# A change to a kernel

A Trainium2 kernel in raw Bass. Each change is traced through the code before it is run; then its result is given, and at the end why.

## The inputs

From the reference program:

~~~python
D_MODEL = 1024
BATCH = 1
SEQ = 512
DEPTH = 2
GRID_W = 64
CTX_LEN = 256
N_Q_HEADS = 8
N_KV_HEADS = 2
HEAD_DIM = 64
ATTN_WIDTH = N_Q_HEADS * HEAD_DIM
KV_WIDTH = N_KV_HEADS * HEAD_DIM
Q_BLOCK = 128
ROPE_THETA = 10000.0
POOL_WINDOWS = (2, 4, 8, 16)
N_POOL_GROUPS = 4
POOL_GROUP_DIM = 128
POOL_WIDTH = N_POOL_GROUPS * POOL_GROUP_DIM
MIX_IN_WIDTH = ATTN_WIDTH + 2 * KV_WIDTH + POOL_WIDTH
MIX_OUT_WIDTH = ATTN_WIDTH + POOL_WIDTH
CONV_WIDTH = D_MODEL
CONV_K = 3
N_EXPERTS = 16
EXPERT_FF = 1024
CAPACITY_FACTOR = 2
NORM_EPS = 1e-6
DEEPNORM_ALPHA = (2 * DEPTH) ** 0.25
DEEPNORM_BETA = (8 * DEPTH) ** -0.25
LRU_WIDTH = D_MODEL // 2
LRU_BLOCKS = 8
LRU_BLOCK = LRU_WIDTH // LRU_BLOCKS
CONV_WIDTH_2 = 4
LRU_C = 8.0
RET_HEADS = 8
RET_DIM = 64
RET_WIDTH = RET_HEADS * RET_DIM
RET_CHUNK = 128
RET_THETA = 10000.0
AB_IN = 2 * LRU_WIDTH + 4 * RET_WIDTH
AB_OUT = LRU_WIDTH + RET_WIDTH
NSA_HEADS = 16
NSA_KV_GROUPS = 4
NSA_HEAD_DIM = 64
CMP_LEN = 32
SLC_LEN = 64
def setup_inputs(seed=0):
    out = dict(first_inputs(seed))
    for name, value in second_inputs(seed + 1).items():
        if name != "x":
            out[name + "_2"] = value
    return out
def setup_inputs(seed=0):
    import zlib
    import numpy as np
    out = dict(_drawn_inputs(seed))
    spreads = {}
    factors = {'ctx': 8.0,
     'c_ctx': 3.017,
     'b_mod': 5.708,
     'q_norm_g': 8.0,
     'k_norm_g': 8.0,
     'pool_scale': 8.0,
     'attn_norm_2': 5.291,
     'gate_a_b_2': 8.0,
     'gate_x_b_2': 8.0,
     'cmp_pe_k_2': 64.0,
     'cmp_pe_v_2': 64.0,
     'ffn_norm_2': 5.931,
     'final_norm_2': 32.632}
    for name, (base, spread) in spreads.items():
        noise = np.random.default_rng([zlib.crc32(name.encode()), seed]).standard_normal(out[name].shape)
        drawn = base * np.exp(spread * noise) if base else spread * noise
        out[name] = __import__('jax').numpy.asarray(drawn.astype(out[name].dtype))
    for name, factor in factors.items():
        out[name] = (out[name] * factor).astype(out[name].dtype)
    return out
~~~

## The kernel

This version passes the check below. Parts that the changes do not touch are left out, as marked.

~~~python
from contextlib import ExitStack
from itertools import islice
import numpy as np
import concourse.bass as bass
from concourse import mybir
F32 = mybir.dt.float32
F32R = mybir.dt.float32r
ALU = mybir.AluOpType
ACT = mybir.ActivationFunctionType
AX = mybir.AxisListType.X
P = 128
D = 1024
S = 512
NT = S // P
# ... lines 15 to 17 left out
E = 16
# ... lines 19 to 24 left out
N_CMP = (S - 32) // 16 + 1
HALF = 512
# ... lines 27 to 37 left out
class Lane:
# ... lines 39 to 43 left out
    def wait_ge(self, sem, value):
        if value > self.seen.get(sem.name, 0):
            self.seen[sem.name] = value
            self.eng.wait_ge(sem, value)
# ... lines 48 to 55 left out
        self.k.note(("end", stage, self.name), self.sem, self.n)
# ... lines 57 to 62 left out
        self.holder, self.turn = [None] * 8, {}
    def take(self, T, job, ring=(0, 8), n=1):
        lo, hi = ring
        at = -(-self.turn.get(ring, 0) // n) * n
        self.turn[ring] = at + n
        i = lo + at % (hi - lo)
        for b in range(i, i + n):
            if self.holder[b] is not None:
                freed = self.k.every("free", *self.holder[b])
                assert freed or self.k.counting, self.holder[b]
                for sem, value in freed:
                    T.wait_ge(sem, value)
            self.holder[b] = job
        self.place[job] = (i, n)
        return self.of(job)
    def of(self, job):
        i, n = self.place[job]
        return self.ap[:, i, :] if n == 1 else self.ap[:, i:i + n, :]
class Arena:
    def __init__(self, nc, offset, words):
        self.nc, self.offset, self.words, self.at, self.made = nc, offset, words, 0, 0
    def place(self, at, shape, dtype=F32):
# ... lines 85 to 148 left out
class Units:
    def __init__(self, k, plan):
        self.k, self.plan = k, plan
        self.n0 = k.n_units
# ... lines 153 to 158 left out
        for key, src, _ in self.plan:
# ... lines 160 to 163 left out
        key, src, take = self.plan[i]
# ... lines 165 to 168 left out
    def hi(self, A, i):
        view, hi, lo = self.views(i)
        A.wait_ge(*self.k.at("landed", self.plan[i][0]))
        A.wait_ge(*self.k.at("unit used", self.n0 + i - 2))
        act(A, hi, view, ACT.Copy, ("unit hi", self.n0 + i))
    def lo(self, V, i):
        view, hi, lo = self.views(i)
        key = self.plan[i][0]
        V.wait_ge(*self.k.at("landed", key))
        V.wait_ge(*self.k.at("unit hi", self.n0 + i))
        done = [("weights used", key)] if self.last_of[key] == i else []
        tt(V, lo, view, hi.bitcast(F32), ALU.subtract, ("unit split", self.n0 + i), *done)
    def ready(self, T, i):
        T.wait_ge(*self.k.at("unit split", self.n0 + i))
        return self.views(i)[1:]
def tt(V, out, a, b, op, *names):
    V.wait_ge(*V.last())
    V.eng.tensor_tensor(out, a, b, op).then_inc(*V.mark(*names))
# ... lines 187 to 192 left out
def stt(V, out, a, s, b, op0, op1, *names):
    V.wait_ge(*V.last())
    V.eng.scalar_tensor_tensor(out, a, s, b, op0, op1).then_inc(*V.mark(*names))
# ... lines 196 to 204 left out
def copy(V, out, in_, *names):
    V.wait_ge(*V.last())
    V.eng.tensor_copy(out, in_).then_inc(*V.mark(*names))
def act(A, out, in_, fn, *names, **kw):
    A.wait_ge(*A.last())
    A.eng.activation(out, in_, fn, **kw).then_inc(*A.mark(*names))
# ... lines 211 to 215 left out
def mm(T, out, lhsT, rhs, start, stop, *names):
    ins = T.eng.matmul(out, lhsT, rhs, start=start, stop=stop)
    if names:
        ins.then_inc(*T.mark(*names))
# ... lines 220 to 272 left out
        self.T, self.V, self.A, self.G, self.Y = (
            Lane(self, n, self.sem(f"{n}_done")) for n in ("pe", "dve", "act", "pool", "sync"))
        self.psum = Psum(self, ctx.enter_context(nc.psum_tensor("psum", [P, 8, HALF], F32))[:, :, :])
# ... lines 276 to 305 left out
    def at(self, *name):
        got = self.table.get(name)
        if got is None:
            assert self.counting or name[0] == "unit used" and name[1] < 0, name
            return self.T.sem, 0
        assert len(got) == 1, name
        return got[0]
# ... lines 313 to 318 left out
        if key not in self.load_sems:
# ... lines 320 to 338 left out
def chunk_units(name, w, c0, c1, n0, n1):
    plan = []
    for p0 in range(c0, c1, 8):
        p1 = min(p0 + 8, c1)
# ... lines 343 to 350 left out
def feature_bank(k, T, units, i, j, x, job, last, ring=(0, 8), chunk=None):
    hi, lo = units.ready(T, i)
    s = slice(j * P, (j + 1) * P)
    bank = k.psum.take(T, job, ring)
# ... lines 355 to 361 left out
def feature_pe(k, T, units, x, job, chunk=None):
    at = 0
# ... lines 364 to 368 left out
def token_pe(k, T, units, tiles, job, width, total, ring=(0, 8), between=None):
# ... lines 370 to 372 left out
        hi, lo = units.ready(T, i)
# ... lines 374 to 400 left out
    def act(self, A):
        k, m = self.k, self.mods[0]
        A.wait_ge(*k.at("cond zero"))
        A.wait_ge(*k.at("loaded", "cond"))
        for i in range(2):
            act(A, m["cond"][:, :, i], m["raw"][:, i, :], ACT.Silu, ("cond", i))
class Modulation(Nothing):
# ... lines 408 to 411 left out
        self.key = ("mod", layer)
        self.steps = self.HALVES
    def pool(self, G):
        d, cols = self.k.dram, self.m["bias_cols"]
# ... lines 416 to 421 left out
    def products(self, T, j, ring=None):
# ... lines 423 to 426 left out
        bank = k.psum.take(T, (*self.key, j), ring or self.ring)
# ... lines 428 to 434 left out
    def sums(self, T, i, ring=None):
# ... lines 436 to 438 left out
        bank = k.psum.take(T, (*self.key, "sum", i), ring or self.ring)
# ... lines 440 to 443 left out
    def part_out(self, lane, j, before=None):
# ... lines 445 to 453 left out
    def sum_out(self, V, i):
        k = self.k
        V.wait_ge(*k.at("full", *self.key, "sum", i))
        bank = k.psum.of((*self.key, "sum", i)).rearrange("p (n g r) -> p n r g", n=4, g=4)
        cols = self.m["cols"][:, 4 * i:4 * i + 4, :]
# ... lines 459 to 527 left out
def spread_pe(k, T, key, diag, ring=(0, 7)):
    for half in range(2):
        T.wait_ge(*k.at("diag", key))
        T.wait_ge(*k.at("ones"))
        bank = k.psum.take(T, (key, "spread", half), ring)
# ... lines 533 to 535 left out
class PostNorm(Nothing):
    alone, reader = False, None
    POOLED = NT - 2
    def __init__(self, k, key, gate_cols, gain_name, bias_name, layer):
        self.k, self.key, self.gate_cols, self.layer = k, key, gate_cols, layer
        self.names = gain_name, bias_name
        self.row, self.diag = k.arena(D), k.arena(NC, P)
# ... lines 543 to 559 left out
        job = (self.key, "out", t, half)
# ... lines 561 to 565 left out
    def z_of(self, t, half=None):
        z = self.z[:, t % self.z.shape[1], :]
        return z if half is None else z[:, half * HALF:(half + 1) * HALF]
    def stats(self, V, t):
        k = self.k
        b = t % self.mv.shape[1]
        if t >= self.z.shape[1]:
            V.wait_ge(*k.at("full", self.reader, "turn", t - self.z.shape[1], 1))
            V.wait_ge(*k.at(self.key, "norm", t - self.z.shape[1]))
        for half in range(2):
# ... lines 576 to 581 left out
    def finish(self, V, t):
        b = t % self.mv.shape[1]
        V.wait_ge(*self.k.at(self.key, "root", t))
        recip(V, self.r[:, b, :], self.r[:, b, :])
        stt(V, self.mv[:, b, 1:2], self.mv[:, b, 0:1], -1.0, self.r[:, b, :], ALU.mult, ALU.mult, (self.key, "shift", t))
    def gained(self, V, t):
        k = self.k
        V.wait_ge(*k.at(self.key, "norm", t))
        if t == 0:
            V.wait_ge(*k.at("loaded", f"{self.key}_gain"))
        tt(V, k.h[:, t, :], self.normed(t), self.gain, ALU.mult, (self.key, "gained", t))
        if t >= self.POOLED or self.alone:
            tt(V, k.h[:, t, :], k.h[:, t, :], self.bias, ALU.add, (self.key, "h", t))
    def normed(self, t):
        self.k.V.wait_ge(*self.k.at(self.reader, "h split", t))
# ... lines 597 to 601 left out
    def norm_act(self, A, t):
        b = t % self.mv.shape[1]
        self.root_act(A, t)
        A.wait_ge(*self.k.at(self.key, "shift", t))
        self.normal(A, t, self.r[:, b, :], self.mv[:, b, 1:2])
# ... lines 607 to 609 left out
    def normal(self, A, t, scale, bias):
        act(A, self.k.h[:, t, :], self.z_of(t), ACT.Identity, (self.key, "norm", t), scale=scale, bias=bias)
    def norm_pool(self, G, t):
        k = self.k
        if t < self.POOLED:
            G.wait_ge(*k.at(self.key, "gained", t))
# ... lines 616 to 622 stand in the diff
        self.k, self.key, self.layer = k, key, layer
        self.names = gain_name, bias_name
        self.gain, self.bias, self.z = memory.gain, memory.bias, memory.z
        self.st, self.mv, self.r = memory.st, memory.mv, memory.r
    def combine(self, V, t, half):
        job = (self.key, "out", t, half)
        V.wait_ge(*self.k.at("full", *job))
        return self.k.psum.of(job)
# ... lines 631 to 645 stand in the diff
            job = (self.key, "out", t, half)
            names = [("free", *job)] + ([(self.key, "norm", t)] if half else [])
            act(A, self.z_of(t, half), self.k.psum.of(job), ACT.Identity, *names, scale=scale, bias=bias)
def project_out_sync(k, Y, key, w):
    for half in range(2):
        k.ring.load(Y, (key, half), rows(w, 0, NC, half * HALF, (half + 1) * HALF))
def project_out_tile(k, T, key, xT, t, ring=(0, 7), halves=(0, 1)):
    for half in halves:
        T.wait_ge(*k.at("landed", (key, half)))
        w = k.ring.pieces[(key, half)]
        job = (key, "out", t, half)
        bank = k.psum.take(T, job, ring)
# ... lines 658 to 662 left out
class MixerOut(Nothing):
    def __init__(self, k, key, before, m, w, xT, gain, bias, layer, heads=False, rest=None):
        self.k, self.key, self.before, self.w, self.xT, self.heads = k, key, before, w, xT, heads
        self.norm = PostNorm(k, key, m["cols"][:, 16:24, 0], gain, bias, layer)
        self.next = None
        self.rest = rest
    def sync(self, Y):
# ... lines 670 to 673 left out
        own = self.w[0:HALF].rearrange("(i g d) n -> i d g n", i=2, g=4)
        for half in range(2):
# ... lines 676 to 704 left out
    def act(self, A):
        self.k.fence(A, self.before)
        self.norm.spread(A, 0)
        for t in range(NT - 1):
            self.norm.norm_act(A, t)
            self.next.split_act(A, t)
            for q in range(2):
                self.next.turned_out(A, t, q)
            self.next.part_out(A, t)
        for q in range(2):
            self.next.turned_out(A, NT - 1, q)
        self.norm.root_act(A, NT - 1)
        A.end(self.key)
        self.next.exp_act(A)
        self.norm.normal_act(A, NT - 1)
        self.next.split_act(A, NT - 1)
# ... lines 721 to 752 left out
def rotate(V, x0, x1, out0, out1, cos, sin, tmp, shape, read=(), done=()):
    n, heads, half = shape
# ... lines 755 to 772 left out
class AttnInputs(Nothing):
    KEY = "attn in"
    KV, FILL, TURN, Q = (0, 3), (2, 4), (0, 2), (4, 8)
    NK = (CTX + S) // P
    PAD = 16
    def __init__(self, k, m, first, cat):
        self.k, self.m, self.first = k, m, first
# ... lines 780 to 789 left out
        self.half = k.arena.place(cat + 6 * S, (2, HALF))
        first.parts = self.inv
# ... lines 792 to 870 left out
        for i, (n0, n1) in enumerate(((0, 4), (4, self.NK))):
# ... lines 872 to 890 left out
        for half in range(2):
# ... lines 892 to 913 left out
        for i, (n0, n1) in enumerate(((0, 4), (4, self.NK))):
# ... lines 915 to 929 left out
        at = 0 if what == "k" else 16 + 16 * what[1]
        return self.st[:, at:at + n]
    def root(self, A, what, n):
        s = self.stat(what, n)
        A.wait_ge(*self.k.at("mean square", what))
        act(A, s, s, ACT.Sqrt, ("root", what))
    def dve(self, V):
        k, m, f = self.k, self.m, self.first
        cols = m["cols"]
        for i in range(2):
            self.kv_units.lo(V, i)
        for half in range(2):
# ... lines 942 to 957 left out
        V.wait_ge(*k.at("root", "k"))
# ... lines 959 to 974 left out
        for h in range(2):
            st = self.stat(("q", h), 16)
            V.wait_ge(*k.at("root", ("q", h)))
# ... lines 978 to 994 left out
    def turn(self, V, x, t0, tiles, heads, *names):
# ... lines 996 to 1001 left out
class Attention(Nothing):
# ... lines 1003 to 1009 left out
        k.arena.at = inputs.heads_end
# ... lines 1011 to 1020 left out
    def pool(self, G):
# ... lines 1022 to 1027 left out
        for g in range(4):
# ... lines 1029 to 1035 left out
            means, own = x.dbl[:, (g + 1) % 2, 0:S], x.pad[:, g, PAD:PAD + S]
# ... lines 1037 to 1046 left out
        last = len(self.steps)
# ... lines 1048 to 1066 left out
        for i, bank, at, n0, n1 in ((0, 0, 0, 0, 512), (1, 1, 256, 0, 256), (1, 2, 0, 256, self.N), (0, 1, 0, 512, self.N)):
# ... lines 1068 to 1089 left out
        job = ("pt", n, i, k0)
# ... lines 1091 to 1101 left out
        for job in ((n, 0, 0), (n, 0, 4), (n, 1, 0)):
# ... lines 1103 to 1105 left out
        bank = k.psum.of(("values", g))
# ... lines 1107 to 1115 left out
    def act(self, A):
        k = self.k
        k.fence(A, AttnInputs.KEY)
        act(A, self.sum[:, self.BUFS - 1, 0:1], k.ones[:, 0:1], ACT.Exp)
        last = len(self.steps)
        for n in range(last + 3):
            if 2 <= n < last + 2:
                self.turned(A, n - 2, 0, 0)
            if n < last:
                b = n % self.BUFS
                A.wait_ge(*k.at("max", n))
                if n >= self.BUFS:
                    A.wait_ge(*k.at("full", "pt", n - self.BUFS, 1, 0))
                for i in range(2):
                    act(A, self.prob[:, b, i, :], self.score_view(n)[:, i, :], ACT.Exp,
                        *([("exp", n), ("free", "scores", n)] if i else []),
                        bias=self.neg[:, b, i:i + 1], scale=1.0, accum_out=self.sum[:, b, i:i + 1])
            if self.last_of_group(n - 3):
                g = self.steps[n - 3][0]
                A.wait_ge(*k.at("full", "values", g))
                act(A, self.m["catT"][:, g, :], k.psum.of(("values", g)), ACT.Copy, ("free", "values", g))
            if (g := self.pool_step(n - 1)) is not None:
                A.wait_ge(*k.at("full", "p out", g))
                act(A, self.m["catT"][:, 4 + g, :], k.psum.of(("p out", g)), ACT.Copy, ("free", "p out", g),
                    scale=self.p_scale[:, g:g + 1])
            if 2 <= n < last + 2:
                self.turned(A, n - 2, 1, 0)
            self.filler.step_act(A, n)
        A.end(self.KEY)
# ... lines 1145 to 1147 left out
        last = len(self.steps)
# ... lines 1149 to 1160 left out
    def normalise(self, V, n):
        b = n % self.BUFS
        sm, pr = self.sum[:, b, :], self.prob[:, b]
# ... lines 1164 to 1167 left out
    for wait in ready:
        T.wait_ge(*wait)
    for c in range(NC):
        job = (key, "turn", c)
        bank = k.psum.take(T, job)
        for t in range(NT):
            tr(T, k, bank[:, t * P:(t + 1) * P], src[:, t, c * P:(c + 1) * P], *([("full", *job)] if t == NT - 1 else []))
class ShortConv(Nothing):
    KEY = "conv"
    def __init__(self, k, m, experts):
        self.k, self.m, self.experts, self.before = k, m, experts, experts.end_key
# ... lines 1179 to 1181 left out
        k.arena.at = experts.work_at
# ... lines 1183 to 1186 left out
        self.norm = experts.norm
        self.gain, self.bias, self.scale, self.shift = (k.arena.place(experts.cols_at + 8 * i, (NC,)) for i in range(4))
        w = k.dram["w_conv_in"]
        plans = [column_units(("conv_in", part), w, part * D, (part + 1) * D) for part in (1, 2, 0)]
        self.units = Units(k, [u for three in zip(*plans) for u in three])
        k.arena.at = top
# ... lines 1193 to 1198 left out
    def pe(self, T):
        k = self.k
        banks = []
        for t in range(NT):
            T.wait_ge(*k.at(self.before, "norm", t))
            for c in range(2 * t + 2):
                first = t if c < 2 * t else 0
# ... lines 1206 to 1215 left out
    def act(self, A):
        k = self.k
        A.wait_ge(*k.at("end", self.before, "pe"))
        self.units.hi(A, 0)
        A.wait_ge(*k.at("conv scales"))
        for c in range(0, NC, 2):
            A.wait_ge(*k.at("conv shifted", c))
            act(A, self.uT[0][:, c, :], self.tmp[:, c % 4, :], ACT.Copy, ("conv u hi", c))
            A.wait_ge(*k.at("full", self.KEY, "turn", c + 1))
            if c >= 4:
                A.wait_ge(*k.at("conv u", c - 3))
            act(A, self.tmp[:, (c + 1) % 4, :], k.psum.of((self.KEY, "turn", c + 1)), ACT.Identity,
                ("free", self.KEY, "turn", c + 1), ("conv shifted", c + 1), scale=self.scale[:, c + 1:c + 2], bias=self.shift[:, c + 1:c + 2])
            A.wait_ge(*k.at("conv shifted", c + 1))
            act(A, self.uT[0][:, c + 1, :], self.tmp[:, (c + 1) % 4, :], ACT.Copy, ("conv u hi", c + 1))
        for n in range(len(self.units)):
            if n + 1 < len(self.units):
                self.units.hi(A, n + 1)
            if n % 3 == 2:
                for j in range(2):
                    i = 2 * (n // 3) + j
                    A.wait_ge(*k.at("full", "conv", "c", i))
                    if i >= 2:
                        A.wait_ge(*k.at("free", "conv", "x", i - 2))
                    act(A, self.c_sb[:, j, :], k.psum.of(("conv", "c", i)), ACT.Copy, ("free", "conv", "c", i))
        A.end(self.KEY)
    def scales(self, V):
        k, cols = self.k, self.m["cols"]
# ... lines 1244 to 1251 left out
    def shifted(self, V, c):
        k = self.k
        V.wait_ge(*k.at("full", self.KEY, "turn", c))
# ... lines 1255 to 1280 left out
    def gate(self, V, i):
# ... lines 1282 to 1286 left out
        ts(V, y, z[:, b, 0:S], self.taps[:, 0, i:i + 1], None, ALU.mult, None)
        stt(V, y, z[:, b, 1:S + 1], self.taps[:, 1, i:i + 1], y, ALU.mult, ALU.add)
        stt(V, y, z[:, b, 2:S + 2], self.taps[:, 2, i:i + 1], y, ALU.mult, ALU.add)
# ... lines 1290 to 1296 stand in the diff
    ROUTING = (0, 3)
    def __init__(self, k, layer, m, before, rest=None):
        self.k, self.layer, self.before, self.rest = k, layer, before, rest
        self.key = ("experts", layer)
        self.end_key = f"scatter{layer}"
        cols = m["cols"]
        self.shift, self.scale, self.gate_cols = cols[:, 24:32, 0], cols[:, 32:40, 0], cols[:, 40:48, 0]
        place, at = k.arena.place, k.arena.at
        self.xeT = place(at, (E // 2, NC, P))
        self.high = place(at, (E // 2, NC, P), F32R)
# ... lines 1307 to 1311 left out
        self.aff, self.rank, self.slot_gate, self.mx, self.best = (
            place(small, (NT, E)), place(small + 64, (NT, E)), place(small + 128, (E,)), place(small + 144, (NT,)),
            place(small + 152, (8,)))
# ... lines 1315 to 1319 left out
        self.slotsT = place(parts, (8, S), F32R)
        onehot = parts + 2 * NT * D
# ... lines 1322 to 1324 left out
        self.pick, self.part, self.shifted, self.logits = (
            place(w + 448, (E,)), place(w + 464, (2, P)), place(w + 720, (NT, E)), place(w + 784, (NT, E)))
# ... lines 1327 to 1330 left out
        self.onehot = [place(onehot + g * NT * HALF, (NT, HALF), F32R) for g in range(2)]
# ... lines 1332 to 1340 left out
        self.row = place(work + 4 * D, (D,))
        assert self.cols_at + 4 * NC <= k.arena.words
        self.norm = SumNorm(k, self.end_key, self, "ln_ffn_g", "ln_ffn_b", layer)
        self.after = self.source = None
    def low_of(self, pair):
        return self.low[min(pair // 2, 2)][:, pair % 2 if pair < 4 else pair - 4, :]
    def order(self):
        jobs = [(t, half) for t in range(NT) for half in range(2)]
        for e in range(E):
            yield "up", e
            if e == 1:
                yield "flip", 0
                yield "rows", 1
                yield "gates", (0, 0)
                yield "turned", 1
            if e == 2:
                yield "gates", (0, 1)
            if e in (3, 5):
                yield "rows", (e + 1) // 2
                yield "gates", (0, (e + 1) // 2)
# ... lines 1361 to 1366 stand in the diff
                yield "flip", e
            if e in (7, 8):
                yield from (("slots", t) for t in (2 * e - 14, 2 * e - 13))
            if e == 8:
                yield from (("gates", (1, pr)) for pr in range(4))
            if 9 <= e <= 12:
# ... lines 1373 to 1381 stand in the diff
        T.wait_ge(*k.at(self.before, "sum", t, q))
        job = (key, "turn", t, q)
        bank = k.psum.take(T, job, (0, 7))
# ... lines 1385 to 1402 left out
        k, key = self.k, self.key
        bank = k.psum.take(T, (key, "rows"), (7, 8))
# ... lines 1405 to 1407 left out
        k, key = self.k, self.key
# ... lines 1409 to 1412 left out
    def logits_pe(self, T, t):
        k, key = self.k, self.key
        T.wait_ge(*k.at(key, "router"))
        for q in range(2):
            T.wait_ge(*k.at("free", key, "turn", t, q))
        bank = k.psum.take(T, (key, "part", t), (0, 7))
# ... lines 1419 to 1424 left out
        k, key = self.k, self.key
# ... lines 1426 to 1430 left out
        k, key = self.k, self.key
        T.wait_ge(*k.at(key, "pick"))
        T.wait_ge(*k.at("free", key, "part", t))
        bank = k.psum.take(T, (key, "logits", t), (0, 7))
        mm(T, bank[:, 0:E], self.part[:, t % 2, :], self.pick, True, True, ("full", key, "logits", t))
    def logits_dve(self, V, t):
        k, key = self.k, self.key
# ... lines 1438 to 1441 left out
        k, key = self.k, self.key
        if t >= 2:
            lane.wait_ge(*k.at("full", key, "part", t - 2))
        job = (key, "turn", t, q)
# ... lines 1446 to 1454 left out
    def pool_row(self, G, t):
        k, key = self.k, self.key
        hi = self.h_parts[0][:, t, :]
        G.wait_ge(*k.at(key, "h hi", t))
        G.wait_ge(*G.last())
        G.eng.tensor_tensor(self.h_parts[1][:, t, :], k.h[:, t, :], hi.bitcast(F32), ALU.subtract).then_inc(
# ... lines 1461 to 1498 left out
    def pe(self, T):
        k, key = self.k, self.key
        T.wait_ge(*k.at(key, "aff"))
        bank = k.psum.take(T, (key, "affT"), self.ROUTING)
# ... lines 1503 to 1528 left out
    def act(self, A):
        k, key = self.k, self.key
        A.wait_ge(*k.at("full", self.before, "out", NT - 1, 1))
        for c in range(NC):
            act(A, self.diag[:, c, :], k.ident, ACT.Copy, *([("diag", self.end_key)] if c == NC - 1 else []),
                scale=self.gate_cols[:, c:c + 1])
        if self.rest:
            self.rest.rest_act(A)
        for half in range(2):
            A.wait_ge(*k.at("full", self.end_key, "spread", half))
            act(A, self.row[:, half * HALF:(half + 1) * HALF], k.psum.of((self.end_key, "spread", half)), ACT.Copy,
                ("free", self.end_key, "spread", half))
        self.rows_act(A, 0)
# ... lines 1542 to 1559 stand in the diff
            after.chunks_act(A)
            after.units.hi(A, 1)
        A.end(self.end_key)
    def nothing(self, lane, e):
        pass
    def dve(self, V):
        k, key = self.k, self.key
        mx, aff = self.mx, self.aff
# ... lines 1568 to 1599 left out
        for t in range(NT):
            self.is_slot(V, 0, t, 2, E // 2)
        for t in range(NT):
            self.is_slot(V, 1, t, 0, E // 2)
        for what, e in self.order():
            {"slots": self.slots_dve, "up": self.up_dve, "down": self.down_dve, "gates": self.gates_dve, "rows": self.rows_dve, "turned": self.turned_dve,
             "gather": self.gather_dve, "back": self.back_dve}.get(what, self.nothing)(V, e)
        after = self.after
        self.norm.norms_dve(V, after)
        if after:
# ... lines 1610 to 1616 stand in the diff
    def pool(self, G):
        k = self.k
        G.wait_ge(*k.at(self.end_key, "back", 0, NT - 1, 1))
        if self.conv:
            self.conv.load_norm(G)
        G.wait_ge(*k.at(self.end_key, "back", 1, NT - 1, 1))
        self.norm.pool_loads(G)
        if self.after:
            k.loads(G, "norm_gains", k.norm_gains)
# ... lines 1626 to 1631 stand in the diff
           self.k.slot_ids.unsqueeze(1).to_broadcast([P, e1 - e0, CAP]),
           self.rank[:, t, 8 * g + e0:8 * g + e1].unsqueeze(2).to_broadcast([P, e1 - e0, CAP]), ALU.is_equal,
           (self.key, "onehot", g, t, e0))
    def rows_pe(self, T, p):
        k, key = self.k, self.key
        own = slice(p * P, (p + 1) * P)
        for half in range(2):
            job = (key, "rows", p, half)
            bank = k.psum.take(T, job, (0, 8) if p else self.ROUTING)
            for t in range(NT):
                T.wait_ge(*k.at(key, "onehot", 0, t, 2 if p else 0))
                T.wait_ge(*k.at(key, "h hi", t))
                T.wait_ge(*k.at(key, "h split", t))
# ... lines 1645 to 1656 left out
    def rows_out(self, lane, p, half):
        job = (self.key, "rows", p, half)
        lane.wait_ge(*self.k.at("full", *job))
        if p >= 2:
            lane.wait_ge(*self.k.at(self.key, "y split", 2 * p - 3))
# ... lines 1662 to 1687 left out
    def gather_pe(self, T, c):
# ... lines 1689 to 1691 left out
        for t in range(NT):
            T.wait_ge(*k.at(self.key, "onehot", 1, t, 0))
            for i, part in enumerate(self.h_parts):
                end = t == NT - 1 and i == 1
                mm(T, bank, part[:, t, long_chunk(c)], self.onehot[1][:, t, :], t == 0 and i == 0, end,
                   *([("full", *job)] if end else []))
    def gates_pe(self, T, job):
        k, key = self.k, self.key
# ... lines 1700 to 1705 stand in the diff
               t == 0, t == NT - 1, *([("full", key, "gates", *job)] if t == NT - 1 else []))
    def gates_dve(self, V, job):
        k, key = self.k, self.key
# ... lines 1709 to 1715 stand in the diff
            T.wait_ge(*k.at("free", key, "gather", NC - 1))
            job = (key, "slots", t, g)
            bank = k.psum.take(T, job)
            for i in range(4):
                tr(T, k, bank[:, i * P:(i + 1) * P], self.onehot[g][:, t, i * P:(i + 1) * P].bitcast(F32),
# ... lines 1721 to 1731 left out
    def up_pe(self, T, e):
# ... lines 1733 to 1735 left out
        for w in ("w_exp_gate", "w_exp_up"):
            bank = k.psum.take(T, (key, w, e))
            for c in range(NC):
                if w == "w_exp_gate" and c % 4 == 0 and e in (0, 2, 4, 6):
                    T.wait_ge(*k.at("free", key, "pair", e // 2, c // 4))
# ... lines 1741 to 1788 left out
    def y_parts(self, e):
        q, pair = slice(64 * (e % 2), 64 * (e % 2) + 64), e // 2
        hi = self.high[q, pair]
        lo, y = [x.rearrange("p (c n) -> p c n", c=NC) for x in (self.low_of(pair)[q, :], self.y[q, :])]
        return hi, lo, y, self.slot_gate[q, e:e + 1]
    def flip_act(self, A, e):
        k, key = self.k, self.key
        A.wait_ge(*k.at("full", key, "hid", e))
        if e >= 2:
            A.wait_ge(*k.at("full", key, "down", e - 2))
        act(A, self.hidT[:, e % 2], k.psum.of((key, "hid", e)).rearrange("p (a b) -> p a b", a=4), ACT.Copy, ("free", key, "hid", e))
        if e:
# ... lines 1801 to 1813 stand in the diff
        k, key = self.k, self.key
        q = slice(64 * (e % 2), 64 * (e % 2) + 64)
        V.wait_ge(*k.at("full", key, "down", e))
# ... lines 1817 to 1860 stand in the diff
        V.wait_ge(*k.at("full", *name))
        if i == 0:
            stt(V, hv, hv, ALPHA, k.psum.of(name), ALU.mult, ALU.add, ("free", *name), (self.end_key, "back", *job))
        else:
            tt(V, hv, hv, k.psum.of(name), ALU.add, ("free", *name), (self.end_key, "back", *job))
class Normed:
# ... lines 1867 to 1876 left out
    def mean(self, V, t0, t1):
        V.wait_ge(*self.k.at(self.key, "square", t1 - 1))
        inverse_root_a(V, self.r[:, t0:t1], self.r[:, t0:t1], 1.0 / D, (self.key, "mean", t1 - 1))
    def root(self, A, t0, t1):
        A.wait_ge(*self.k.at(self.key, "mean", t1 - 1))
        act(A, self.r[:, t0:t1], self.r[:, t0:t1], ACT.Sqrt, (self.key, "root", t1 - 1))
    def diagonals(self, V, t0, t1):
        k = self.k
        V.wait_ge(*k.at(self.key, "root", t1 - 1))
        recip(V, self.r[:, t0:t1], self.r[:, t0:t1])
        for t in range(t0, t1):
            ts(V, self.diag[:, t, :], k.ident, self.r[:, t:t + 1], None, ALU.mult, None, (self.key, "diag", t))
# ... lines 1889 to 1911 left out
    def hi(self, A, t):
        k = self.k
        A.wait_ge(*k.at("loaded", "norm_gains"))
        for c in range(NC):
            job = (self.key, "turn", t, c // 4)
            A.wait_ge(*k.at("full", *job))
            act(A, self.dst[0][:, c, t * P:(t + 1) * P], k.psum.of(job)[:, c % 4 * P:(c % 4 + 1) * P], ACT.Copy,
                (self.key, "hi", t, c), scale=self.gain[:, c:c + 1])
# ... lines 1920 to 1927 left out
    def lo(self, V, t):
        k = self.k
        V.wait_ge(*k.at("loaded", "norm_gains"))
        for c in range(NC):
            job, s = (self.key, "turn", t, c // 4), slice(t * P, (t + 1) * P)
            V.wait_ge(*k.at(self.key, "hi", t, c // 4 * 4 + 3))
            names = [("free", *job)] if c % 4 == 3 else []
            if t == NT - 1:
                names.append((self.key, "x", c))
            stt(V, self.dst[1][:, c, s], k.psum.of(job)[:, c % 4 * P:(c % 4 + 1) * P], self.gain[:, c:c + 1],
                self.dst[0][:, c, s].bitcast(F32), ALU.mult, ALU.subtract, *names)
# ... lines 1939 to 1945 left out
    def chunks_act(self, A):
        k = self.k
        A.wait_ge(*k.at("loaded", "norm_gains"))
        for c in range(NC):
            A.wait_ge(*k.at("full", self.key, "turn", c))
# ... lines 1951 to 2008 left out
    def act(self, A):
        self.k.fence(A, self.before)
        self.after.units.hi(A, 0)
        for t in range(NT):
            self.after.tile_act(A, t)
        A.end(self.key)
    def pool(self, G):
        G.end(self.key)
class SplitOut(ResidualOut):
# ... lines 2018 to 2047 left out
    def tile(self, T, t, half):
# ... lines 2049 to 2051 left out
        T.wait_ge(*k.at(self.key, "x split", t))
        for c in range(NC):
            T.wait_ge(*k.at(self.key, "weights split", 4 * half + c // 2))
# ... lines 2055 to 2091 left out
    def act(self, A):
        self.k.fence(A, self.before)
        self.input_hi(A, 1)
        for i in range(4):
            self.weights_hi(A, i)
        self.input_hi(A, 2)
        self.input_hi(A, 3)
        for i in range(4, 8):
            self.weights_hi(A, i)
        self.input_hi(A, 0)
        self.after.units.hi(A, 0)
        for t in range(NT):
            self.after.tile_act(A, t)
        A.end(self.key)
class Swiglu(Nothing):
    GROUP = 12
    def __init__(self, k, layer, before, ring):
# ... lines 2109 to 2117 left out
        for f0 in range(0, NF, self.GROUP):
# ... lines 2119 to 2121 left out
            down = [Units(k, chunk_units(("w2", layer, half), w2, f0, f1, half * HALF, (half + 1) * HALF)) for half in range(2)]
# ... lines 2123 to 2150 left out
    def act(self, A):
        self.k.fence(A, self.before)
        todo = islice(self.all_units(), 2, None)
        before = None
        for f0, f1, up, down in self.groups:
            for n in range(len(up)):
                if f0 or n:
                    self.next_hi(A, todo)
                if n % 2:
                    for b in range(2):
                        self.gate_act(A, f0, n, b, before)
            for half in range(2):
                for i in range(len(down[half])):
                    self.next_hi(A, todo)
            before = (self.key, "out", f0, 1, NT - 1)
        self.after.tail_act(A)
        A.end(self.key)
# ... lines 2168 to 2175 left out
    def gate_act(self, A, f0, n, b, before):
        k = self.k
        gate = self.up_job(f0, n - 1, b)
        j = f0 + n // 2 * 2 + b
        A.wait_ge(*k.at("full", *gate))
# ... lines 2181 to 2213 left out
    def gate_dve(self, V, f0, n, b, before):
        k = self.k
        gate, up = self.up_job(f0, n - 1, b), self.up_job(f0, n, b)
        j = f0 + n // 2 * 2 + b
        V.wait_ge(*k.at("free", *gate))
# ... lines 2219 to 2236 left out
class Recurrent(Nothing):
# ... lines 2238 to 2240 left out
    FILL, O, TURNED = (0, 2), (2, 3), (3, 4)
# ... lines 2242 to 2369 left out
    def project_pe(self, T, part, t, half):
        k = self.k
        T.wait_ge(*k.at("landed", (self.KEY, half)))
        T.wait_ge(*k.at(self.KEY, "weights split", part, half))
        high, low = self.weights(part, half)
# ... lines 2375 to 2377 left out
        for c in range(4):
            i = 4 * part + c
            T.wait_ge(*k.at(self.KEY, "x split", i))
# ... lines 2381 to 2391 left out
    def weights_hi(self, A, part, half):
# ... lines 2393 to 2395 left out
        A.wait_ge(*k.at("unit used", u.n0 + part))
        act(A, self.weights(part, half)[0], k.ring.pieces[(self.KEY, half)][:, 4 * part:4 * part + 4, :], ACT.Copy,
            (self.KEY, "weights hi", part, half))
    def weights_lo(self, V, part, half):
        k = self.k
        high, low = self.weights(part, half)
# ... lines 2402 to 2459 left out
    def act(self, A):
# ... lines 2461 to 2512 left out
        for p in range(4):
# ... lines 2514 to 2517 left out
            A.wait_ge(*k.at("ret mean square", p))
# ... lines 2519 to 2537 left out
    def dve(self, V):
# ... lines 2539 to 2541 left out
        for phase in range(-2, 12):
# ... lines 2543 to 2568 left out
            if phase == 6:
                for j in range(4):
                    r, i, u = self.r[:, j, :], self.i[:, j, :], self.u[:, j, :]
                    V.wait_ge(*k.at("lru root", j))
# ... lines 2573 to 2664 left out
    def scaled(self, V, p):
# ... lines 2666 to 2670 left out
        V.wait_ge(*k.at("ret root", p))
# ... lines 2672 to 2681 left out
class SparseInputs(Nothing):
    KEY = "nsa in"
    BUFS = 8
    def __init__(self, k, before):
# ... lines 2686 to 2711 left out
        first = dict(q0=0, q1=512, s=1536, w=2048, g=2560)
# ... lines 2713 to 2740 left out
    def pe(self, T):
# ... lines 2742 to 2758 left out
        T.wait_ge(*k.at("nsa gates"))
# ... lines 2760 to 2917 left out
    def compress_dve(self, V, i):
        k = self.k
        places = [(slice(32 * j, 32 * j + N_CMP), self.vc[:, j, :]) for j in range(4)] if i else [(slice(0, N_CMP), self.cmp_tm)]
        for p in range(2):
            V.wait_ge(*k.at("full", "cmp down", i, p))
# ... lines 2923 to 2930 left out
class SparseAttention(Nothing):
# ... lines 2932 to 2954 left out
    def first(self, n):
# ... lines 2956 to 3008 left out
    def transposes(self, T, n):
# ... lines 3010 to 3012 left out
        pr = self.prob_view(n)
# ... lines 3014 to 3078 left out
    def act(self, A):
        k = self.k
        k.fence(A, SparseInputs.KEY)
        last = len(self.units)
        for n in range(last + 4):
            if n >= 4 and self.last(n - 4):
                self.values_out(A, *self.units[n - 4][:2])
            if n < last:
                self.exps(A, n)
            if 2 <= n < last + 2:
                self.turned(A, n - 2, 0)
                if self.late(n - 2):
                    self.turned(A, n - 2, 1)
        A.end(self.KEY)
# ... lines 3093 to 3095 left out
    def exps(self, A, n):
# ... lines 3097 to 3099 left out
        pr, sc = self.prob_view(n), self.scores_view(n)
# ... lines 3101 to 3129 left out
    def maxima(self, V, n):
# ... lines 3131 to 3135 left out
        if branch == 0:
# ... lines 3137 to 3143 left out
            pr = self.prob_view(n)[:, :, 0:N_CMP]
# ... lines 3145 to 3151 left out
    def normalise(self, V, n):
# ... lines 3153 to 3155 left out
        pr = self.prob_view(n)
        gates = self.x.gates[:, t, :].rearrange("p (a g r b) -> p b g a r", a=2, g=2, b=3)[:, branch]
        V.wait_ge(*k.at("nsa exp", n))
        if branch == 0:
            sm = self.sum[:, b, :]
            pr = pr[:, :, 0:N_CMP]
# ... lines 3162 to 3175 left out
class Final(Nothing):
# ... lines 3177 to 3184 left out
    def tail_act(self, A):
        for t in range(NT):
            A.wait_ge(*self.k.at(self.before, "h", t))
            act(A, self.scaled[:, t, :], self.k.h[:, t, :], ACT.Square, ("final square", t), accum_out=self.r[:, t:t + 1])
            A.wait_ge(*self.k.at("final mean", t))
            act(A, self.r[:, t:t + 1], self.r[:, t:t + 1], ACT.Sqrt, ("final root", t))
    def tail_dve(self, V, add):
# ... lines 3192 to 3194 left out
        for t in range(NT):
# ... lines 3196 to 3200 left out
            V.wait_ge(*k.at("final root", t))
# ... lines 3202 to 3209 left out
def plan(k, out):
# ... lines 3211 to 3222 left out
    first = FirstModulation(k, 0, m0, AttnInputs.FILL)
# ... lines 3224 to 3258 left out
    q_at, n0 = last + 2 * NC * S, second_ffn.norm.units.n0
# ... lines 3260 to 3304 left out
def kernel(**inputs):
# ... lines 3306 to 3328 left out
    for name, v in a.items():
        v = np.ascontiguousarray(v)
        arrays[f"in_{name}"] = v
        dram[name] = nc.dram_tensor(f"in_{name}", v.shape, F32, kind="ExternalInput").ap()
# ... lines 3333 to 3336 left out
~~~

## The check

Each version is built for the chip and then run in the instruction-level simulator with its race detector on. The run must end, and the outputs must be finite and agree with the reference within bounds. A version can fail by a data race, a semaphore race, a deadlock, NaN or inf, wrong values, a read of memory that it has not written, or a refusal by the build. The simulator fills memory that was never written with NaN and refuses most reads of bytes that still belong to an earlier tile.

## Change 1, to the kernel above

~~~diff
--- before.py
+++ after.py
@@ -616,7 +616,6 @@
             G.wait_ge(*G.last())
             G.eng.tensor_tensor(k.h[:, t, :], k.h[:, t, :], self.bias, ALU.add).then_inc(*G.mark((self.key, "h", t)))
 class SumNorm(PostNorm):
-    POOLED = NT - 1
     def normed(self, t):
         return self.z_of(t)
     def __init__(self, k, key, memory, gain_name, bias_name, layer):
@@ -631,15 +630,14 @@
     def norms_dve(self, V, after=None):
         for t in range(NT):
             self.stats(V, t)
+            if after and t == NT - 1:
+                after.mean(V, 0, 1)
+                after.diagonals(V, 0, 1)
+            elif after and t:
+                self.gained(V, t - 1)
             self.finish(V, t)
-            if not after:
-                continue
-            if t == NT - 1:
-                after.mean(V, 0, 1)
-            if t:
-                self.gained(V, t - 1)
         if after:
-            after.diagonals(V, 0, 1)
+            self.gained(V, NT - 2)
             self.gained(V, NT - 1)
     def normal(self, A, t, scale, bias):
         for half in range(2):
@@ -1290,7 +1288,7 @@
         V.wait_ge(*k.at("full", "conv", "b", i))
         tt(V, y, y, k.psum.of(("conv", "b", i)), ALU.mult, ("free", "conv", "b", i))
 class Experts(Nothing):
-    PARTS = ((0, 4), (4, 6), (6, 8))
+    PARTS = ((0, 4), (4, 6))
     AHEAD = 6
     BESIDE = (3, 4, 4, 5, 6, 6, 7, 7)
     conv = None
@@ -1361,6 +1359,8 @@
             yield from (("gather", c) for c in range(NC) if self.BESIDE[c] == e)
             if e in (3, 5):
                 yield "turned", (e + 1) // 2
+            if e == E - 1:
+                yield from (("plus", j) for j in jobs[:2])
             if e:
                 yield "down", e - 1
             if e:
@@ -1373,9 +1373,9 @@
                 yield from (("back", (0, *j)) for j in jobs[2 * (e - 9):2 * (e - 8)])
             if e in (13, 14):
                 yield from (("back", (1, *j)) for j in jobs[4 * (e - 13):4 * (e - 12)])
-        yield from (("plus", j) for j in jobs[:2])
+        yield from (("plus", j) for j in jobs[2:4])
         yield "down", E - 1
-        yield from (("plus", j) for j in jobs[2:self.AHEAD])
+        yield from (("plus", j) for j in jobs[4:self.AHEAD])
         yield from (("back", (2, *j)) for j in jobs)
     def turn_pe(self, T, t, q):
         k, key = self.k, self.key
@@ -1542,18 +1542,18 @@
         self.turned_act(A, 0)
         for what, e in self.order():
             {"slots": self.slots_act, "up": self.up_act, "flip": self.flip_act, "rows": self.rows_act, "turned": self.turned_act}.get(what, self.nothing)(A, e)
-        self.down_act(A, E - 1)
         after = self.after
         for t in range(NT):
-            if after and t == NT - 1:
+            self.norm.norm_act(A, t)
+            if after and t == 0:
+                after.units.hi(A, 0)
+            if after and t == NT - 2:
                 A.wait_ge(*k.at("end", self.end_key, "pe"))
                 after.square(A, 0)
-            self.norm.norm_act(A, t)
+                after.root(A, 0, 1)
         if after:
-            after.root(A, 0, 1)
             after.square(A, 1)
             after.square(A, 2)
-            after.units.hi(A, 0)
             after.root(A, 1, 3)
             after.square(A, 3)
             after.root(A, 3, 4)
@@ -1610,7 +1610,6 @@
             for t0, t1 in ((1, 3), (3, 4)):
                 after.mean(V, t0, t1)
                 after.diagonals(V, t0, t1)
-            after.units.lo(V, 0)
             after.chunks_dve(V)
             after.units.lo(V, 1)
         V.end(self.end_key)
@@ -1626,6 +1625,7 @@
             G.wait_ge(*k.at("loaded", f"{self.end_key}_gain"))
             for t in range(NT):
                 self.norm.norm_pool(G, t)
+            self.after.units.lo(G, 0)
         G.end(self.end_key)
     def is_slot(self, V, g, t, e0, e1):
         tt(V, self.onehot[g][:, t, e0 * CAP:e1 * CAP].rearrange("p (e j) -> p e j", j=CAP),
@@ -1700,6 +1700,15 @@
         g, pr = job
         bank = k.psum.take(T, (key, "gates", *job))
         pair = 4 * g + pr
+        if pair == E // 2 - 1:
+            for e in range(2):
+                for half in range(2):
+                    for t in range(NT):
+                        end = t == NT - 1
+                        mm(T, bank[64 * half:64 * half + 64, 2 * e:2 * e + 2],
+                           self.onehot[g][:, t, pr * P + 64 * e:pr * P + 64 * e + 64].bitcast(F32), self.aff[:, t, 2 * pair:2 * pair + 2],
+                           t == 0, end, *([("full", key, "gates", *job)] if end and e and half else []))
+            return
         for t in range(NT):
             T.wait_ge(*k.at(key, "onehot", g, t, 0 if g or pr == 0 else 2))
             mm(T, bank[:, 0:2], self.onehot[g][:, t, pr * P:(pr + 1) * P].bitcast(F32), self.aff[:, t, 2 * pair:2 * pair + 2],
@@ -1709,7 +1718,8 @@
         g, pr = job
         pair = 4 * g + pr
         V.wait_ge(*k.at("full", key, "gates", *job))
-        copy(V, self.slot_gate[:, 2 * pair:2 * pair + 2], k.psum.of((key, "gates", *job))[:, 0:2], ("free", key, "gates", *job))
+        own = slice(0, 4, 3) if pair == E // 2 - 1 else slice(0, 2)
+        copy(V, self.slot_gate[:, 2 * pair:2 * pair + 2], k.psum.of((key, "gates", *job))[:, own], ("free", key, "gates", *job))
     def slots_pe(self, T, t):
         k, key = self.k, self.key
         for g in range(2):
@@ -1801,13 +1811,9 @@
             self.down_act(A, e - 1)
     def down_act(self, A, e):
         k, key = self.k, self.key
+        if e >= E - 2:
+            return
         hi, lo, y, gate = self.y_parts(e)
-        if e == E - 1:
-            for half in range(2):
-                s = slice(4 * half, 4 * half + 4)
-                A.wait_ge(*k.at(key, "y", e, half))
-                act(A, hi[:, s], y[:, s], ACT.Copy, (key, "y hi", e, half), scale=gate)
-            return
         A.wait_ge(*k.at("free", key, "down", e))
         act(A, hi, y, ACT.Copy, (key, "y hi", e), scale=gate)
     def down_dve(self, V, e):
@@ -1817,44 +1823,60 @@
         for half in range(2):
             V.wait_ge(*k.at("free", self.end_key, "spread", half))
             rows_, cols = slice(64 * half, 64 * half + 64), slice(half * HALF, (half + 1) * HALF)
-            tt(V, self.y[q, cols], k.psum.of((key, "down", e))[rows_, :], self.row[rows_, cols], ALU.mult, (key, "y", e, half),
-               *([("free", key, "down", e)] if half else []))
+            names = [(key, "y", e, half)] + ([("free", key, "down", e)] if half else [])
+            out, bank, row = self.y[q, cols], k.psum.of((key, "down", e))[rows_, :], self.row[rows_, cols]
+            if e >= E - 2:
+                stt(V, out, bank, self.slot_gate[rows_, e:e + 1], row, ALU.mult, ALU.mult, *names)
+            else:
+                tt(V, out, bank, row, ALU.mult, *names)
+        if e >= E - 2:
+            return
         hi, lo, y, gate = self.y_parts(e)
-        if e == E - 1:
-            for half in range(2):
-                s = slice(4 * half, 4 * half + 4)
-                V.wait_ge(*k.at(key, "y hi", e, half))
-                stt(V, lo[:, s], y[:, s], gate, hi[:, s].bitcast(F32), ALU.mult, ALU.subtract, (key, "y split", e, half))
-            return
         V.wait_ge(*k.at(key, "y hi", e))
         stt(V, lo, y, gate, hi.bitcast(F32), ALU.mult, ALU.subtract, (key, "y split", e))
     def back_pe(self, T, job):
         k = self.k
         i, t, half = job
+        if i == len(self.PARTS):
+            name = (self.end_key, "out", t, half)
+            if 2 * t + half >= self.AHEAD:
+                self.plus_pe(T, (t, half))
+            T.wait_ge(*k.at(self.key, "y", E - 1, half))
+            mm(T, k.psum.of(name), self.slotsT[:, E // 2 - 1, t * P:(t + 1) * P].bitcast(F32), self.y[:, half * HALF:(half + 1) * HALF],
+               False, True, ("full", *name))
+            return
         p0, p1 = self.PARTS[i]
-        T.wait_ge(*k.at(self.key, "y split", 2 * p1 - 1, *([half] if p1 == E // 2 else [])))
+        T.wait_ge(*k.at(self.key, "y split", 2 * p1 - 1))
         T.wait_ge(*k.at("free", self.key, "slots", t, 0))
         T.wait_ge(*k.at("free", self.key, "slots", t, 1))
-        last = i == len(self.PARTS) - 1
-        name = (self.end_key, "out", t, half) if last else (self.end_key, "part", *job)
-        if last and 2 * t + half >= self.AHEAD:
-            self.plus_pe(T, (t, half))
-        bank = k.psum.of(name) if last else k.psum.take(T, name)
+        name = (self.end_key, "part", *job)
+        self.pairs_pe(T, k.psum.take(T, name), p0, p1, t, half, True, ("full", *name))
+    def pairs_pe(self, T, bank, p0, p1, t, half, first, *names):
         for pair in range(p0, p1):
             s = self.slotsT[:, pair, t * P:(t + 1) * P]
             end = pair == p1 - 1
-            mm(T, bank, s, self.high[:, pair, 4 * half:4 * half + 4, :], pair == p0 and not last, False)
-            mm(T, bank, s, self.low_of(pair)[:, half * HALF:(half + 1) * HALF], False, end, *([("full", *name)] if end else []))
+            mm(T, bank, s, self.high[:, pair, 4 * half:4 * half + 4, :], pair == p0 and first, False)
+            mm(T, bank, s, self.low_of(pair)[:, half * HALF:(half + 1) * HALF], False, end and bool(names), *(names if end else ()))
     def plus_pe(self, T, job):
         k = self.k
         t, half = job
         T.wait_ge(*k.at(self.end_key, "back", 1, t, half))
-        bank = k.psum.take(T, (self.end_key, "out", t, half))
+        i = 2 * t + half
+        if i == 0:
+            self.first_bank = k.psum.turn[0, 8]
+        own = {4: 7, 5: 3, 6: 2, 7: 6}.get(i)
+        if own is None:
+            bank = k.psum.take(T, (self.end_key, "out", t, half))
+        else:
+            b = (self.first_bank + own) % 8
+            bank = k.psum.take(T, (self.end_key, "out", t, half), (b, b + 1))
         mm(T, bank, k.ident, k.h[:, t, half * HALF:(half + 1) * HALF], True, False)
+        T.wait_ge(*k.at(self.key, "y split", E - 3))
+        self.pairs_pe(T, bank, E // 2 - 2, E // 2 - 1, t, half, False)
     def back_dve(self, V, job):
         k = self.k
         i, t, half = job
-        if i == len(self.PARTS) - 1:
+        if i == len(self.PARTS):
             return
         name = (self.end_key, "part", *job)
         hv = k.h[:, t, half * HALF:(half + 1) * HALF]
~~~

### Trace

1. The hunks in order.
- `SumNorm` drops `POOLED = NT - 1` and inherits `NT - 2`, so the bias of tile 2 moves from Pool to DVE.
- `norms_dve` reorders `gained`, `mean`, `diagonals` and `finish`.
- `PARTS` loses (6, 8).
- `order` moves two "plus" jobs before "down" 14 and two before "down" 15.
- `Experts.act` drops `down_act(E - 1)`, and moves `units.hi(A, 0)`, `square(A, 0)` and `root(A, 0, 1)`.
- `units.lo(V, 0)` becomes `units.lo(G, 0)`.
- `gates_pe`/`gates_dve` give pair 7 two column pairs on each partition half.
- `down_act`/`down_dve` apply the gate directly for e = 14, 15, with no split.
- `back_pe`, `pairs_pe` and `plus_pe` put pair 6 into "plus", pair 7 as fp32 into the last "back", and choose explicit banks.
- `back_dve` follows the new `PARTS` length.

2. Norm order with `after`. DVE runs: stats0, finish0; stats1, gained0, finish1; stats2, gained1, finish2; stats3, mean(0,1), diagonals(0,1), finish3; gained2, gained3. ACT runs: norm0, unit hi 0, norm1, norm2, wait on the end of pe, square0, root(0,1), norm3. Is there a cycle? `mean` needs square 0, which ACT issues after norm2; norm2 needs finish2, already issued. `diagonals` needs root 0, which needs only `mean`. finish3 needs root 3, and that follows stats3. gained3 needs norm 3, which follows finish3. ACT then squares tiles 1 and 2, and h 2 comes from gained2. No cycle is found.

3. If `mv` has two slots, may stats2 overwrite slot 0 while ACT still reads it? gained0 waits for ("norm", 0) and stands before stats2; gained1 stands before stats3. Closed by `V.wait_ge(*k.at(self.key, "norm", t))`. Without `after`, stats and finish run as before.

4. `POOLED` = 2. `gained` adds the bias for t >= 2 and marks ("h", t); `norm_pool` acts for t < 2. Each tile's "h" has exactly one writer. The gain wait at t == 0 precedes the DVE bias add, as it already did for tile 3.

5. `units.hi(A, 0)` now precedes the wait on the end of pe. Could it write bytes that PE still reads? It keeps its own waits, "landed" and "unit used" at n0 + i - 2, and the index counts across stages through `self.n0 = k.n_units`. The buffers' placement is left out, so an alias with Experts' memory cannot be judged.

6. `units.lo(G, 0)`. The helper is `V.eng.tensor_tensor(...)`, so it runs on Pool with SBUF operands and a subtract, the form `pool_row` uses. It waits for "landed" and for "unit hi", and ACT produces the latter after norm0. The lo buffer's readers in earlier units are covered through the hi's "unit used" wait. The mark goes through the lane passed in, so `ready` finds Pool's semaphore. The line sits inside the `if self.after` indentation.

7. Gates of pair 7 (g = 1, pr = 3). Groups (e, half) are issued as (0,0), (0,1), (1,0), (1,1), each finished over t = 0..3 before the next starts. The `start` of (1,0) clears bits on partitions 0–63, columns 0–1 included. The Trainium skill's PSUM page says that only bits are cleared and data stay; no later matmul adds to columns 0–1. Each half repeats the 64 slots of expert e. `slice(0, 4, 3)` picks columns 0 and 3: expert 14 with its own affinity, and expert 15 with its own. The values are right.

8. The early return skips the onehot wait. Jobs (1,0), (1,1) and (1,2) come first in `for pr in range(4)`, and (1,0) waits on ("onehot", 1, t, 0) for all four t on the same queue. The same-named event covers the group. `pe` begins with the "aff" wait.

9. `down_dve` for e = 14, half 1: PSUM rows 64–127, scalar `slot_gate[64:128, 14:15]`, `row[64:128, cols]`, output `y[0:64, 512:1024]`. There is one PSUM input; scalar and SBUF tensor start in one quadrant. `stt` waits for `V.last()`, which covers the earlier copy into `slot_gate`. Overwriting y: the split of 12 or 13 is earlier on DVE and waited for "y hi", so ACT's read is over.

10. Removed "y hi" and "y split" for 14 and 15: who still waits for them? `rows_out` uses 2p - 3, at most 3. `back_pe` uses 7 and 11; `plus_pe` uses 13. No printed wait names 14 or 15.

11. Does "plus" at e = 15 wait on something later? It needs "back" 1 for (0,0) and (0,1), done by DVE at e = 13, and "y split" 13. That needs down 13, issued at e = 14, and ACT's "y hi" 13, inside `flip_act(14)`, whose hid is also issued at e = 14. Both precede it. The reads of high/low pair 6 follow "y split" 13, which itself followed "y hi" 13.

12. Banks, with F the counter at plus 0: plus 0, 1 take F, F+1; down 14 takes F+2; hid 15 takes F+3; plus 2, 3 take F+4, F+5; down 15 takes F+6. Then own = 7, 3, 2, 6 gives plus 4..7 banks F+7, F+3, F+2, F+6. All eight are distinct. Ring (b, b+1) yields index b since `at % 1` is 0, and `holder` still supplies the free waits. The takes of hid and down are left out; the constants agree with one bank each.
F+7 held an up bank of expert 15; down 15's bank is freed by DVE at half 1. Neither free needs the norms.

13. The counter stays at F+7, so the next stage's first take meets out (2,0) rather than a tile-0 bank. For ShortConv, c = 0 waits for norm 2 and c = 3 takes F+2, freed at norm 3. Would that lock? The norms need stats, finish and the "out" products, all issued before that stage. It delays PE only. With `after`, the end of pe no longer needs any norm, so ACT's wait is satisfiable.

14. Last "back": waits ("y", 15, half), the DVE event after y 14 as well. slotsT pair 7 on partitions 0–63 meets expert 14, 64–127 expert 15; both operands are fp32, slotsT by bitcast. `start` is False after plus's True on the whole bank, so it accumulates. Pairs 0–3, 4–5, 6 and 7 are each summed once. The slots waits were made in "back" 0 for every t.

15. PE now reads y to the end of the stage. A buffer laid over y, such as z, would clash; the placements are left out and no printed line shows it.

16. No fault follows from the printed lines. The riskiest new access is PE's fp32 read of `y`, closed against its writer by `T.wait_ge(*k.at(self.key, "y", E - 1, half))`. The residual doubt lies in unseen placements around y and the unit buffers. The forecast is a pass.

Verdict before the run: it passes the check (chance of passing: 76 in 100).

### Result

The version failed with a data race.

~~~text
RaceCondition: Single-core race (core 0)
WRITE(weight_ring) without proper synchronization with prior op READ(weight_ring) which is Pool instruction #82, but this WRITE is only synchronized with Pool instructions through #81. The current op is SDMA packets on HWDGE queue of SP (qSPDynamicHW) engines 0,1,2,3,4,5,6,7,8,9,10,11,12,13,14,15 (#236 on engine 0).
Prior Instruction I-19970 :  PL TensorTensor wait:S[pool_done]>=33 out=[dt.float32r@scratch2_50_set:[[2048, 128], [1, 2048]]] in=[dt.float32@weight_ring_set:[[12288, 128], [512, 8], [1, 256]], dt.float32@scratch1_49_set:[[2048, 128], [1, 2048]]] op=AluOpType.subtract  update:S[pool_done]++1
Current Instruction I-802 :  SP DMACopy wait:S[dve_done]>=803 out=[dt.float32@weight_ring_set:[[12288, 128], [512, 8], [1, 512]]] in=[dt.float32@in_ab_w_in_2_set+1536:[[3072, 128], [393216, 8], [1, 512]]] queue=qSPDynamicHW mode=Copy oob_is_err=True cce_op=AluOpType.bypass single_packet=False ant_dge_precooked=True  update:S[slot0_landed]+=16
~~~

## Trying a fix

The SP load I-802 overwrites a ring slot after only `dve_done>=803`, while Pool #82, I-19970, a float32r subtract over 256 columns, reads it; the SP load is ordered with Pool only through #81. That subtract is `self.after.units.lo(G, 0)`. `Units.lo` marks ("weights used", key) only where `self.last_of[key] == i`. The wait is on a DVE count, so a later unit of the 512-column piece, likely unit 1, carries the mark. While all splits ran on DVE, its order covered unit 0; the move to Pool broke that. Step 6 checked the lo buffer and `ready`, not the release. A repair can order Pool's read before the DVE mark. A DVE wait for unit 0's split before `after.units.lo(V, 1)` does so and keeps the split on Pool. No other printed split changed lane.

~~~diff
--- before.py
+++ after.py
@@ -1612,4 +1612,5 @@
                 after.diagonals(V, t0, t1)
             after.chunks_dve(V)
+            V.wait_ge(*k.at("unit split", after.units.n0))
             after.units.lo(V, 1)
         V.end(self.end_key)
~~~

Every DVE split from unit 1 on now follows Pool's split of unit 0, so the released slot carries that read as well. No cycle appears: Pool needs gained 0 and 1, the load and unit hi 0, and none of these needs DVE's split of unit 1. The wait adds no instruction with a mark, so no count shifts. What remains is a second fault hidden behind this one, such as an alias around y or the unit buffers. Chance of passing: 84 in 100.

The patched version passed the check.

The run confirms that the race on `weight_ring` is gone and that no other fault shows in the simulator; the patched version was not run on a chip. That unit 1 carries the release mark stays a guess at left-out lines. The patch cures the fault. It gives up letting DVE split unit 1 before Pool has split unit 0. The SP load could instead wait for Pool's split as well, in lines left out.

## Why change 1 failed

The deciding rule is the code's single mark per key, given only by a key's last unit, together with the Trainium skill's architecture page: engines run in parallel and synchronise only through semaphores. Before the change, DVE split both units, and `V.wait_ge(*V.last())` made the last unit's mark cover the earlier read. On a chip the DMA could overwrite weights that a delayed Pool still reads, giving wrong low parts (not run).

The trace in hindsight. Step 6 went wrong. It checked operand legality, "landed", "unit hi" and the lo buffer's earlier readers, then said of marks only "The mark goes through the lane passed in, so `ready` finds Pool's semaphore." That covers "unit split" only. The other mark of `Units.lo`, "weights used", was never followed. It was assumed that moving one unit to another lane moves everything that speaks for its read.

The printed `self.last_of[key] == i` shows that a key can span several units. With the neighbouring `after.units.lo(V, 1)` left on DVE, the question was whether DVE waits for Pool before marking, and none of the printed lines between does so. The patched version adds that wait.

Step 16 then placed the residual doubt on y and the unit buffers' placement and ranked PE's read of `y` as riskiest. The release of the source piece in the weight ring, which the moved instruction reads, was visited by no step.

To carry over. When one of several readers of a shared buffer moves to another engine, find the mark that releases the buffer. If the last reader alone gives it, check that this mark comes after the moved reader's end, or that whatever overwrites the buffer waits for the moved reader as well.
